# A change to a kernel

A Trainium2 kernel in raw Bass. Each change is traced through the code before it is run; then its result is given, and at the end why.

## The inputs

From the reference program:

~~~python
D_MODEL = 1024
BATCH = 1
SEQ = 256
DEPTH = 1
DEC_BATCH = 8
DEC_SEQ = 8
PAST_LEN = 2048
PAGE_SIZE = 128
GLA_HEADS = 4
GLA_DK = D_MODEL // 8
GLA_DV = D_MODEL // 4
GLA_KEY = GLA_HEADS * GLA_DK
GLA_VAL = GLA_HEADS * GLA_DV
GATE_RANK = 16
GATE_NORMALIZER = 16.0
GLA_CHUNK = 64
RMS_EPS = 1e-6
POOL_GROUPS = 4
POOL_WIDTH = D_MODEL // 2
POOL_GC = POOL_WIDTH // POOL_GROUPS
POOL_WINDOWS = (2, 4, 8, 16)
POOL_WMAX = 16
POOL_BUF = POOL_WMAX - 1
N_EXPERTS = 32
TOP_K = 4
D_FF = D_MODEL
SWIGLU_LIMIT = 7.0
GLU_ALPHA = 1.702
MOE_BLOCK = 128
LN_EPS = 1e-5
DEEPNORM_ALPHA = (2.0 * DEPTH) ** 0.25
DEEPNORM_BETA = (8.0 * DEPTH) ** -0.25
IN_SIZES = (GLA_KEY, GLA_KEY, GLA_VAL, GATE_RANK, GLA_VAL, POOL_WIDTH, D_MODEL, D_MODEL)
N_IN = sum(IN_SIZES)
kernel_name = 'gla_pool_gated_moe_deepnorm_step'
~~~

The reference program's inputs, by name, type and shape:

~~~text
x_prompt: float32 [1, 256, 1024]
x_sample: float32 [8, 8, 1024]
state_gla: float32 [1, 8, 4, 128, 256]
state_pool: float32 [1, 8, 15, 512]
w_in: float32 [1, 1024, 5648]
w_gk2: float32 [1, 16, 512]
b_gk: float32 [1, 512]
gla_norm_w: float32 [1, 256]
w_branch_gla: float32 [1, 1024, 1024]
w_pool_grp: float32 [1, 4, 128, 128]
pool_scale: float32 [1, 512]
w_branch_pool: float32 [1, 512, 1024]
b_gates: float32 [1, 2048]
w_out: float32 [1, 1024, 1024]
ln1_g: float32 [1, 1024]
ln1_b: float32 [1, 1024]
w_router: float32 [1, 1024, 32]
b_router: float32 [1, 32]
w_gu: float32 [1, 32, 1024, 2048]
b_gu: float32 [1, 32, 2048]
w_down: float32 [1, 32, 1024, 1024]
b_down: float32 [1, 32, 1024]
ln2_g: float32 [1, 1024]
ln2_b: float32 [1, 1024]
~~~

## The kernel

This version passes the check below. Parts that the changes do not touch are left out, as marked.

~~~python
from contextlib import ExitStack
import concourse.bass as bass
from concourse import mybir
D = 1024
KC = D // 128
NP, B, L = 256, 8, 8
NS = B * L
NT = NP + NS
HEADS, DK, DV = 4, 128, 256
C = 64
PBUF = 15
WMAX = 16
# ... lines 13 to 15 left out
RANKS = 24
ALPHA = 2.0 ** 0.25
LIMIT, GLU_ALPHA = 7.0, 1.702
# ... lines 19 to 33 stand in the diff
EXP_UNITS = UP_UNITS + DOWN_UNITS
# ... lines 35 to 41 stand in the diff
               + [("kvs", h, i) for i in range(4)] + [("ga", 2 * h), ("ga", 2 * h + 1), ("rms", h)]]
            + [("u", i) for i in range(4)] + [("ba", i) for i in range(8)]
# ... lines 44 to 49 left out
NO = {p: n for n, p in enumerate(PRODUCTS)}
# ... lines 51 to 59 left out
PERIOD = 4
CST = {}
# ... lines 62 to 66 left out
def constants():
# ... lines 68 to 70 left out
    def put(name, value):
        at, n = CST[name]
# ... lines 73 to 91 left out
NID = NE * (PASSES - 1)
XT = 0
QR = 2560
# ... lines 95 to 100 stand in the diff
VR = 10240
KLT = 13312
OT = 14848
# ... lines 104 to 109 left out
CONST = 26624
BGU = CONST + NCST
COLS = BGU + 512
DEC = COLS + 32
BR = DEC + 48
MISC = BR + 32
ARENA = MISC + 64
# ... lines 117 to 139 left out
MORE_SLOTS = 18432
def build(nc, x_p, x_s, state_gla, state_pool, w_in, w_gk2, b_gk, gla_norm_w, w_bgla, w_grp, pool_scale,
# ... lines 142 to 147 left out
    ACT = mybir.ActivationFunctionType
    ds = bass.ds
# ... lines 150 to 157 stand in the diff
        ps = [ctx.enter_context(nc.psum_tensor(f"bank{i}", [128, 512], f32)) for i in range(8)]
        def reg(at, n, *dims, p=128, p0=0):
            v = ar[p0:p0 + p, at:at + n]
            if len(dims) == 1:
                v = v.rearrange("p (a b) -> p a b", a=dims[0])
            if len(dims) == 2:
                v = v.rearrange("p (a b c) -> p a b c", a=dims[0], b=dims[1])
            return v
        def cst(name, p=128, n=None):
# ... lines 167 to 173 stand in the diff
        ke = reg(KE, HEADS * NT, HEADS)
        bb = reg(BB, HEADS * NT, HEADS)
        ee = reg(EE, HEADS * NT, HEADS)
        xr = reg(VR, 3 * D, 3)
        v = xr
        klt = reg(KLT, 3 * 512, 3)
        ot = reg(OT, 8 * NT, 8)
# ... lines 181 to 187 left out
        ss_st = [reg(SS, B * DV, B), reg(SO, B * DV, B)]
        gs = reg(G, 8 * NT, 8)
# ... lines 190 to 196 stand in the diff
        spb = reg(SP, 512, p=B * PBUF)
        wgrp = reg(SP + 512, 512, 4)
# ... lines 199 to 203 left out
        wlr = reg(KE, KC * 16, KC)
        wgk2 = ar[0:16, KE + 128:KE + 640]
        lrt = ar[0:16, KE + 640:KE + 960]
        rows = ar[0:26, KE + 960:KE + 1088]
# ... lines 208 to 211 left out
        cols = reg(COLS, 26)
# ... lines 213 to 246 left out
        filled = [sem(f"slot{i}_filled") for i in range(SLOTS)]
        bank_full = [sem(f"bank{i}_full") for i in range(8)]
        bank_free = [sem(f"bank{i}_free") for i in range(8)]
        x_in = sem("x_in")
        cst_in = sem("cst_in")
        small_in = sem("small_in")
        bgu_in = sem("bgu_in")
        starts_in = sem("starts_in")
        ss_in = [sem(f"ss_in{i}") for i in range(HEADS)]
        x_again = sem("x_again")
        late_in = sem("late_in")
        ln1_in = sem("ln1_in")
        ln2_in = sem("ln2_in")
        stored_s = sem("stored_s")
# ... lines 261 to 267 stand in the diff
        soft_ready = sem("soft_ready")
        diff_ready = sem("diff_ready")
        exp_ready = sem("exp_ready")
        qk_in = sem("qk_in")
# ... lines 272 to 281 left out
        ot_ready = sem("ot_ready")
# ... lines 283 to 288 left out
        pg_ready = sem("pg_ready")
# ... lines 290 to 325 left out
        def full(name):
            n = NO[name]
            return bank_full[n % 8], n // 8 + 1
        def freed(name):
            return bank_free[NO[name] % 8]
        def bank(name):
            return ps[NO[name] % 8]
        def unit_landed(kind, i):
            n = UNIT_NO[(kind, i)]
# ... lines 335 to 347 stand in the diff
            return filled[s], value if m is None else m * (16 * PERIOD * EXP_UNITS // SLOTS) + value
# ... lines 349 to 364 stand in the diff
            return view[:, :, NP:NT].rearrange("p h (c i) -> p h c i", i=L)
        block = ctx.enter_context(nc.Block())
        @block.sync
        def _(sp):
            for t, (t0, n) in enumerate(TILES):
# ... lines 370 to 383 stand in the diff
                if kind in COL0:
                    src = w_in[0, :, COL0[kind] + 256 * i:COL0[kind] + 256 * (i + 1)]
                    sp.dma_start(dst.rearrange("p (c n) -> p c n", c=KC),
                                 src.rearrange("(c p) n -> p c n", p=128)).then_inc(filled[n % RING], 16)
                elif kind == "bb":
                    src = w_bpool[0, :, 512 * i:512 * (i + 1)]
                    sp.dma_start(dst.rearrange("p (c n) -> p c n", c=4),
                                 src.rearrange("(c p) n -> p c n", p=128)).then_inc(filled[n % RING], 16)
                else:
                    w = w_bgla if kind == "ba" else w_out
                    src = w[0, :, 256 * i:256 * (i + 1)]
                    sp.dma_start(dst.rearrange("p (c n) -> p c n", c=KC),
                                 src.rearrange("(c p) n -> p c n", p=128)).then_inc(filled[n % RING], 16)
            def load_unit(is_up, e, j, pos):
                s = POSITIONS[pos]
                dst = slot_view(pos)
                if is_up:
                    src = w_gu[0, ds(e, 1), j * 128:(j + 1) * 128, :].rearrange("e p n -> p (e n)")
                    sp.dma_start(dst, src).then_inc(filled[s], 16)
                else:
                    src = w_down[0, ds(e, 1), j * 256:(j + 1) * 256, :].rearrange("e (c p) n -> p (e c) n", p=128)
                    sp.dma_start(dst.rearrange("p (c n) -> p c n", c=2), src).then_inc(filled[s], 16)
            def next_unit(n, m=None):
                was_up, e, j = unit_at(n - SLOTS)
                count = e * (UP_UNITS if was_up else DOWN_UNITS) + j + 1
                if m is not None:
                    count = m * (PERIOD * (UP_UNITS if was_up else DOWN_UNITS)) + count
                sp.wait_ge(up_used if was_up else down_used, count)
                is_up, e, j = unit_at(n)
                load_unit(is_up, e if m is None else m * PERIOD + e, j, n % SLOTS)
            sp.wait_ge(stored_s, 16 * HEADS)
            sp.wait_ge(stored_p, 16 * HEADS)
            sp.wait_ge(po_ready, 5)
            sp.wait_ge(stored, 16 * 2)
# ... lines 418 to 424 stand in the diff
                next_unit(n)
            with sp.Fori(0, (NE - 3) // PERIOD) as loop:
# ... lines 427 to 431 left out
            sp.wait_ge(lists_ready, 1)
            count = sp.value_load(n_later[0:1, 0:1], min_val=0, max_val=RANKS)
            with sp.If(count > 0):
                with sp.Fori(0, count) as b:
                    e = sp.value_load(later[0:1, 1, ds(b, 1)], min_val=0, max_val=NE - 1)
                    sp.wait_ge(down_used, b * DOWN_UNITS + NE * DOWN_UNITS)
# ... lines 438 to 447 left out
        def _(pool):
            pool.dma_start(bgu_rows, b_gu[0, :, :]).then_inc(bgu_in, 16)
            pool.dma_start(starts, c_starts).then_inc(starts_in, 16)
            pool.dma_start(brt, b_router[0:1, :].broadcast_to([128, NE])).then_inc(starts_in, 16)
# ... lines 452 to 456 left out
            for h in range(HEADS):
                pool.wait_ge(sp_ready, 4 * (h + 1))
                pool.dma_start(ngp[0, 0, h, :, :], sp_st[:, h % 2, 3, :]).then_inc(stored_p, 16)
                pool.wait_ge(ss_ready, h + 1)
                pool.dma_start(ngs[0, :, h, :, :].rearrange("b d v -> d b v"), ss_st[h % 2]).then_inc(stored_s, 16)
# ... lines 462 to 471 stand in the diff
            pool.dma_start(wgrp, w_grp[0, :, :, :].rearrange("g c d -> c g d")).then_inc(late_in, 16)
            pool.dma_start(wrt, w_router[0, :, :].rearrange("(c p) n -> p c n", p=128)).then_inc(late_in, 16)
            pool.dma_start(nps[0, :, 0:PBUF - L, :], state_pool[0, :, L:PBUF, :]).then_inc(stored, 16)
            pool.wait_ge(pool_out_ready, 2)
            pool.dma_start(npp[0, 0, :, :], pool_out_p).then_inc(stored, 16)
# ... lines 477 to 482 stand in the diff
            pool.dma_start(lists, c_lists).then_inc(late_in, 16)
            pool.wait_ge(*full(("lg", 1)))
            pool.dma_start(bdn_rows, b_down[0, :, :]).then_inc(bgu_in, 16)
            pool.dma_start(ln2[0], ln2_g[0:1, :].broadcast_to([128, D])).then_inc(ln2_in, 16)
            pool.dma_start(ln2[1], ln2_b[0:1, :].broadcast_to([128, D])).then_inc(ln2_in, 16)
            pool.wait_ge(stored, 16 * 2)
        @block.tensor
        def _(pe):
            mm = nc.tensor.matmul
            def claim(name):
                n = NO[name]
# ... lines 494 to 509 stand in the diff
            for c in range(KC):
                o = claim(("xt", c))
                for t, (t0, n) in enumerate(TILES):
                    last = nc.tensor.transpose(o[:, t0:t0 + n], xr[0:n, t, c * 128:(c + 1) * 128], ident[0:n, 0:n])
                last.then_inc(full(("xt", c))[0], 1)
            pe.wait_ge(xt_ready, KC)
# ... lines 516 to 524 stand in the diff
            weights_times("q", 0, xt)
# ... lines 526 to 538 left out
            def tokens_times(kind, j, t, acts):
                w = unit(kind, j).rearrange("p (c n) -> p c n", c=KC)
                t0 = TILES[t][0]
                o = claim((kind, j, t))
                for c in range(KC):
                    last = mm(o[:, 0:256], acts[c][:, t0:t0 + 128], w[:, c, :], start=c == 0, stop=c == KC - 1)
                last.then_inc(full((kind, j, t))[0], 1)
            def samples_times(kind, s, acts, counted=None):
                name = (kind + "s", s)
                o = claim(name)
                for c in range(KC):
                    if counted is not None:
                        pe.wait_ge(counted, c + 1)
                    for side in range(2):
                        w = unit(kind, 2 * s + side).rearrange("p (c n) -> p c n", c=KC)
# ... lines 554 to 566 stand in the diff
                for h in range(HEADS):
                    last = mm(o[0:n, h * n:(h + 1) * n], ke[:, h, t0:t0 + n], qe[:, h, t0:t0 + n], start=True, stop=True)
# ... lines 569 to 577 left out
            for h in range(HEADS):
# ... lines 579 to 596 left out
                for vc in range(2):
                    o = outs[vc]
                    f0 = h * DV + vc * 128
# ... lines 600 to 608 left out
                for i in range(4):
# ... lines 610 to 613 left out
                    last.then_inc(full(("kvs", h, i))[0], 1)
# ... lines 615 to 618 left out
                for vc in range(2):
                    last = mm(o[:, 0:NT], cst("ones"), sq[:, vc, :], start=vc == 0, stop=vc == 1)
# ... lines 621 to 629 stand in the diff
                last = nc.tensor.transpose(o[:, g * 120:(g + 1) * 120], spb[:, g * 128:(g + 1) * 128],
# ... lines 631 to 644 left out
            for g in range(4):
                pe.wait_ge(po_ready, g + 2)
                o = claim(("grp", g))
# ... lines 648 to 654 stand in the diff
                    pe.wait_ge(h_ready, h_count + half)
                    o = claim(("ht", t, half))
                    for c in range(4):
                        f0 = (4 * half + c) * 128
                        last = nc.tensor.transpose(o[:, c * n:(c + 1) * n], hrow[0:n, t, f0:f0 + 128], ident[0:n, 0:n])
                    last.then_inc(full(("ht", t, half))[0], 1)
# ... lines 661 to 665 left out
            for j in range(4):
                pe.wait_ge(*unit_landed("out", j))
# ... lines 668 to 735 left out
            def scatter(pair, blocks):
                pe.wait_ge(res_ready, blocks)
                pe.wait_ge(slot_ready, pair + 1)
                for i in range(6):
                    t, half = i // 2, i % 2
# ... lines 741 to 793 left out
            count = pe.value_load(n_later[0:1, 0:1], min_val=0, max_val=RANKS)
# ... lines 795 to 806 left out
        def _(act):
            A = nc.scalar.activation
            steps = [0]
            def link(ins):
# ... lines 811 to 862 stand in the diff
                    act.wait_ge(*full(("o", h, vc)))
                    A(sq[:, vc, :], bank(("o", h, vc))[:, 0:NT], ACT.Square).then_inc(sq_ready, 1)
                    A(ot[:, 2 * h + vc, :], bank(("o", h, vc))[:, 0:NT], ACT.Copy).then_inc(freed(("o", h, vc)), 1)
                for i in (2 * h, 2 * h + 1):
# ... lines 867 to 872 stand in the diff
                A(rms, bank(("rms", h))[:, 0:NT], ACT.Sqrt, bias=eps_rms, scale=1.0 / DV)\
# ... lines 874 to 907 stand in the diff
                    act.wait_ge(*full(("ht", t, half)))
                    A(ot[:, 4 * half:4 * half + 4, t0:t0 + n],
                      bank(("ht", t, half))[:, 0:4 * n].rearrange("p (c n) -> p c n", n=n), ACT.Copy)\
                        .then_inc(ht_ready, 1)
            for i, t in enumerate(ORDER):
                n = TILES[t][1]
                act.wait_ge(var_ready, i + 1)
                A(rstd[0:n], mv[0:n, 1:2], ACT.Sqrt, bias=eps_ln[0:n]).then_inc(std_ready, 1)
                turned_h(t)
                act.wait_ge(ht_ready, 2 * i + 2)
                for half in range(2):
                    act.sem_inc(freed(("ht", t, half)), 1)
# ... lines 920 to 961 left out
            count = act.value_load(n_later[0:1, 0:1], min_val=0, max_val=RANKS)
# ... lines 963 to 970 left out
            for t, (t0, n) in enumerate(TILES):
                act.wait_ge(var_ready, t + 4)
                A(rstd[0:n], mv[0:n, 1:2], ACT.Sqrt, bias=eps_ln[0:n]).then_inc(std_ready, 1)
        @block.vector
        def _(dve):
            V = nc.vector
            steps = [0]
            def link(ins):
# ... lines 979 to 995 stand in the diff
                    .then_inc(freed(("gk", i)), 1)
# ... lines 997 to 1002 stand in the diff
            link(V.tensor_tensor_scan(reg(EE, HEADS * NT), starts, reg(BB, HEADS * NT), 0.0, ALU.mult, ALU.add))
            for t, n in ((0, C), (1, L)):
                cum, dif, rest = by_chunk(ee, t), by_chunk(bb, t), by_chunk(bl, t)
                shape = list(cum.shape)
# ... lines 1007 to 1012 stand in the diff
            V.tensor_tensor(ke[:, :, :], ke[:, :, :], k[:, :, :], ALU.mult).then_inc(qk_ready, 1)
            V.tensor_tensor(q[:, :, :], q[:, :, :], eb[:, :, :], ALU.mult).then_inc(qk_ready, 1)
            V.tensor_tensor(k[:, :, :], k[:, :, :], bl[:, :, :], ALU.mult).then_inc(qk_ready, 1)
# ... lines 1016 to 1021 stand in the diff
                dve.wait_ge(*full(("a", t)))
                m = cst("pmask" if t < 2 else "smask", p=n).bitcast(i32)
                for h in range(HEADS):
                    last = V.copy_predicated(at_[0:n, t, h * n:(h + 1) * n], m, bank(("a", t))[0:n, h * n:(h + 1) * n])
                last.then_inc(at_ready, 1)
            dve.wait_ge(at_ready, 3)
            for t in range(3):
                dve.sem_inc(freed(("a", t)), 1)
            dve.wait_ge(klt_ready, 3)
            dve.wait_ge(*full(("kt", 2)))
            for h in range(HEADS):
                if h:
                    dve.wait_ge(*full(("kvs", h - 1, 3)))
# ... lines 1035 to 1039 left out
                for c in range(4):
                    name = ("kv", h, c % 2)
                    src = bank(name)[:, (c // 2) * DV:(c // 2 + 1) * DV]
                    dve.wait_ge(*full(name))
                    if c == 0:
                        V.tensor_copy(sp_st[:, h % 2, 0, :], src).then_inc(sp_ready, 1)
                    else:
                        dve.wait_ge(sp_ready, 4 * h + c)
                        V.scalar_tensor_tensor(sp_st[:, h % 2, c, :], sp_st[:, h % 2, c - 1, :], dec[:, h, c:c + 1],
                                               src, ALU.mult, ALU.add).then_inc(sp_ready, 1)
                dve.wait_ge(sp_ready, 4 * h + 4)
                dve.sem_inc(freed(("kv", h, 0)), 1)
                dve.sem_inc(freed(("kv", h, 1)), 1)
                for i in (2 * h, 2 * h + 1):
                    dve.wait_ge(*full(("g", i)))
# ... lines 1055 to 1060 stand in the diff
                    ins = V.scalar_tensor_tensor(ss_st[h % 2][:, b, :], ss_st[h % 2][:, b, :], dec[:, h, 4 + b:5 + b],
                                                 bank(name)[:, (b % 2) * DV:(b % 2 + 1) * DV], ALU.mult, ALU.add)
                    if b % 2:
                        ins.then_inc(freed(name), 1)
                for i in range(4):
# ... lines 1066 to 1071 stand in the diff
                    dve.wait_ge(freed(("o", h, vc)), NO[("o", h, vc)] // 8 + 1)
                    i = 2 * h + vc
                    dve.wait_ge(freed(("g", i)), NO[("g", i)] // 8 + 1)
                    last = V.scalar_tensor_tensor(ot[:, i, :], ot[:, i, :], cols[:, 20 + vc:21 + vc], rms,
                                                  ALU.mult, ALU.mult)
                link(last)
# ... lines 1078 to 1088 stand in the diff
            dve.wait_ge(u_ready, 4)
            dve.wait_ge(freed(("pb",)), NO[("pb",)] // 8 + 1)
# ... lines 1091 to 1098 left out
            for g in range(4):
                cp, cs = up_pad[:, g, :], us_pad[:, g, :, :]
                lo = 0
# ... lines 1102 to 1109 left out
                at = CST["rcnt"][0] + CONST + 16 * g
                link(V.tensor_tensor(win[(g + 1) % 2][0][:, 0:16], cp[:, PBUF:PBUF + 16], ar[:, at:at + 16], ALU.mult))
                V.tensor_tensor(po[:, g, 0:16], win[(g + 1) % 2][0][:, 0:16], up_pad[:, g, PBUF:PBUF + 16], ALU.subtract)
                V.scalar_tensor_tensor(po[:, g, 16:NP], cp[:, PBUF + 16:], w, up_pad[:, g, PBUF + 16:], ALU.mult,
                                       ALU.subtract)
# ... lines 1115 to 1120 stand in the diff
                ins = V.tensor_tensor(gb[:, i, :], gb[:, i, :], bank(("bb", i))[:, 0:NT], ALU.mult)
                ins.then_inc(freed(("bb", i)), 1)
                dve.wait_ge(freed(("bb", i)), NO[("bb", i)] // 8 + 1)
                V.tensor_tensor(ga[i], ga[i], gb[:, i, :], ALU.add).then_inc(merged, 1)
            dve.wait_ge(x_again, 48)
            normed = [0]
            def stats(src, n, half):
                V.bn_stats(st6[0:n, half, :], src[:, half * 512:(half + 1) * 512]).then_inc(ln_step, 1)
                normed[0] += 1
            def layer_norm(src, dst, n, count, done, gain, bias):
                dve.wait_ge(ln_step, normed[0])
                V.bn_aggr(mv[0:n], st6[0:n, :, :]).then_inc(var_ready, 1)
                dve.wait_ge(var_ready, count)
# ... lines 1134 to 1218 left out
            def add_pieces(pair):
                for i in range(6):
                    t, half = i // 2, i % 2
# ... lines 1222 to 1273 left out
            for r in range(RANKS // 8):
                src = found[:, (r % 2) * NID:(r % 2 + 1) * NID]
# ... lines 1276 to 1298 left out
            count = dve.value_load(n_later[0:1, 0:1], min_val=0, max_val=RANKS)
# ... lines 1300 to 1324 left out
def kernel(**inputs):
# ... lines 1326 to 1333 left out
    for name, a in named:
        arrays[f"in_{name}"] = a
        args.append(nc.dram_tensor(f"in_{name}", a.shape, _mybir.dt.from_np(a.dtype), kind="ExternalInput").ap())
    for i, shape in enumerate(OUTPUTS):
        args.append(nc.dram_tensor(f"out_{i}", shape, _mybir.dt.float32, kind="ExternalOutput").ap())
# ... lines 1339 to 1341 left out
~~~

## The check

Each version is built for the chip and then run in the instruction-level simulator with its race detector on. The run must end, and the outputs must be finite and agree with the reference within bounds. A version can fail by a data race, a semaphore race, a deadlock, NaN or inf, wrong values, a read of memory that it has not written, or a refusal by the build. The simulator fills memory that was never written with NaN and refuses most reads of bytes that still belong to an earlier tile. The race detector takes semaphore waits and drains, with what follows from them, as order. Queue order serves between TensorE's matmuls and transposes, except in the row-tile case below; on another engine it does not order a compute instruction's write after an earlier compute instruction's read, whatever the distance. It also counts as data races, when nothing orders them, two engines on one PSUM bank and 32-partition quadrant, reads included; two matmuls from different row tiles of one tiling mode into one bank and quadrant; and two Pool instructions in which different Q7 cores both read or both write the same 16 partitions, the cores being counted from each operand's start partition. A wait on an engine's compute instruction covers its earlier compute instructions. Most reads of SBUF or PSUM bytes last written under another tensor's name are refused, padding included.

## Change 1, to the kernel above

~~~diff
--- before.py
+++ after.py
@@ -19,15 +19,19 @@
 RMS_EPS, LN_EPS = 1e-6, 1e-5
 TILES = [(0, 128), (128, 128), (256, 64)]
 ORDER = (2, 0, 1)
-RING = 12
+RING = 8
+HIGH = 8
+XLOW = 10
 MORE = 4
-SLOTS = RING + MORE
+MORE_AT = 12
+SLOTS = MORE_AT + MORE
 UNIT = 2048
 MIX_UNITS = ([("k", i) for i in range(2)] + [("q", i) for i in range(2)] + [("v", i) for i in range(4)]
              + [(kind, i) for i in range(4) for kind in ("g", "ga")]
              + [("u", i) for i in range(2)] + [("ba", i) for i in range(4)] + [("gb", i) for i in range(4)]
              + [("bb", i) for i in range(2)]
              + [("out", i) for i in range(4)])
+NSPLIT = len(MIX_UNITS) - 4
 UNIT_NO = {u: n for n, u in enumerate(MIX_UNITS)}
 NMIX = len(MIX_UNITS)
 UP_UNITS, DOWN_UNITS = KC, KC // 2
@@ -35,7 +39,7 @@
 COL0 = {"q": 0, "k": 512, "v": 1024, "lr": 2048, "g": 2064, "u": 3088, "ga": 3600, "gb": 4624}
 PRODUCTS = ([("xt", i) for i in range(KC)] + [("k", i) for i in range(4)] + [("lr",), ("cols",)] + [("q", 0)]
             + [("gk", i) for i in range(4)] + [("q", i) for i in range(1, 4)] + [("bgt",)]
-            + [x for s in range(2) for x in [("v", j, t) for j in (2 * s, 2 * s + 1) for t in range(2)] + [("vs", s)]]
+            + [("v", j, t) for j in range(4) for t in range(3)]
             + [("a", t) for t in range(3)] + [("kt", t) for t in range(3)]
             + [x for h in range(HEADS) for x in
                [("kv", h, 0), ("kv", h, 1), ("o", h, 0), ("o", h, 1), ("g", 2 * h), ("g", 2 * h + 1)]
@@ -95,6 +99,7 @@
 KR = 3840
 QE = 5120
 KE = 6400
+WLR = 7680
 BB = 7680
 EE = 8960
 GA2 = 9216
@@ -150,8 +155,12 @@
     with ExitStack() as ctx:
         def sem(name):
             return ctx.enter_context(nc.semaphore(name))
+        f32r = mybir.dt.float32r
+        with nc.sbuf_tensor("arena_r", [128, ARENA], f32r) as ar_r, \
+                nc.sbuf_tensor("ring_r", [128, MORE_AT, UNIT], f32r) as ring_r:
+            pass
         ar = ctx.enter_context(nc.sbuf_tensor("arena", [128, ARENA], f32))
-        ring = ctx.enter_context(nc.sbuf_tensor("ring", [128, RING, UNIT], f32))
+        ring = ctx.enter_context(nc.sbuf_tensor("ring", [128, MORE_AT, UNIT], f32))
         top_idx = ctx.enter_context(nc.sbuf_tensor("top_idx", [128, 8], u32))
         later = ctx.enter_context(nc.sbuf_tensor("later", [1, 2, RANKS], i32))
         n_later = ctx.enter_context(nc.sbuf_tensor("n_later", [1, 8], i32))
@@ -167,7 +176,13 @@
             at, full = CST[name]
             return ar[0:p, CONST + at:CONST + at + (n or full)]
         ident = cst("ident")
-        xt = reg(XT, KC * NT, KC)
+        def reg_r(at, n, dim):
+            return ar_r[:, at:at + n].rearrange("p (a b) -> p a b", a=dim)
+        xt = (reg_r(XT, KC * NT, KC),
+              ring_r[:, XLOW:XLOW + 2, :].rearrange("p s n -> p (s n)")[:, 0:KC * NT].rearrange("p (a b) -> p a b", a=KC))
+        wlr_parts = (reg_r(WLR, KC * 128, KC), reg_r(WLR + KC * 128, KC * 128, KC))
+        o_parts = (reg_r(VR, 8 * NT, 8), reg_r(OT, 8 * NT, 8))
+        pg = (reg_r(QR, 4 * NT, 4), reg_r(XT, 4 * NT, 4))
         q = reg(QR, HEADS * NT, HEADS)
         k = reg(KR, HEADS * NT, HEADS)
         qe = reg(QE, HEADS * NT, HEADS)
@@ -190,7 +205,6 @@
         ga = [reg(QE + (2 + i) * NT, NT) if i < 6 else reg(GA2 + (i - 6) * NT, NT) for i in range(8)]
         gb = reg(OT, 8 * NT, 8)
         klm = reg(KR, B * DK, B, p=NS)
-        pg = reg(QR, 4 * NT, 4)
         po = reg(KR, 4 * NT, 4)
         up_pad = reg(BB, 4 * (PBUF + NP), 4)
         us_pad = reg(KLT, 4 * B * (PBUF + L), 4, B)
@@ -261,7 +275,15 @@
         stored_p = sem("stored_p")
         stored = sem("stored")
         y_stored = sem("y_stored")
+        xt_high = sem("xt_high")
         xt_ready = sem("xt_ready")
+        wlr_high = sem("wlr_high")
+        wlr_ready = sem("wlr_ready")
+        high_ready = sem("high_ready")
+        split_ready = sem("split_ready")
+        o_high = sem("o_high")
+        o_split = sem("o_split")
+        pg_high = sem("pg_high")
         cols_ready = sem("cols_ready")
         lr_ready = sem("lr_ready")
         z_ready = sem("z_ready")
@@ -335,13 +357,41 @@
             return filled[n % RING], 16 * (n // RING + 1)
         def unit(kind, i):
             return ring[:, UNIT_NO[(kind, i)] % RING, :]
-        POSITIONS = [RING + i for i in range(MORE)] + [(NMIX + i) % RING for i in range(RING)]
+        LAST = {}
+        for kind, i in MIX_UNITS:
+            if kind == "v":
+                LAST[(kind, i)] = ("v", i, 2)
+            elif kind == "out":
+                LAST[(kind, i)] = (kind, i, 1)
+            elif kind == "bb":
+                LAST[(kind, i)] = (kind, 4 * i + 3)
+            else:
+                LAST[(kind, i)] = (kind, 2 * i + 1)
+        AFTER = {}
+        for n, (kind, i) in enumerate(MIX_UNITS[:NSPLIT - 2]):
+            for half in range(2):
+                if kind == "v":
+                    p = ("v", i, 2)
+                else:
+                    p = (kind, 2 * i + half)
+                AFTER.setdefault(p, []).append((n + 2, half))
+        def parts(n):
+            chunks = 4 if MIX_UNITS[n][0] == "bb" else KC
+            return [x.rearrange("p (c n) -> p c n", c=chunks)
+                    for x in (ring[:, n % RING, :], ring_r[:, HIGH + n % 2, :], ring_r[:, n % RING, :])]
+        def half_of(view, half):
+            n = view.shape[2] // 2
+            return view[:, :, half * n:(half + 1) * n]
+        POSITIONS = ([MORE_AT + i for i in range(MORE)] + [XLOW, XLOW + 1] + [(NMIX + i) % RING for i in range(4)]
+                     + [HIGH, HIGH + 1] + [(NMIX + i) % RING for i in range(4, 8)])
+        FREE_AFTER = ([None] * MORE + [("gb", 7)] * 2 + [LAST[u] for u in MIX_UNITS[-8:-4]] + [LAST[("bb", 1)]] * 2
+                      + [LAST[u] for u in MIX_UNITS[-4:]])
         MIX_FILLS = [len(range(s, NMIX, RING)) if s < RING else 0 for s in range(SLOTS)]
         def slot_view(pos):
             s = POSITIONS[pos]
-            if s < RING:
+            if s < MORE_AT:
                 return ring[:, s, :]
-            return reg(MORE_SLOTS + (s - RING) * UNIT, UNIT)
+            return reg(MORE_SLOTS + (s - MORE_AT) * UNIT, UNIT)
         def landed(n, m=None):
             s = POSITIONS[n % SLOTS]
             value = 16 * (MIX_FILLS[s] + n // SLOTS + 1)
@@ -349,16 +399,6 @@
         def landed_later(pos, b):
             s = POSITIONS[pos]
             return filled[s], b * 16 + 16 * (MIX_FILLS[s] + NE * EXP_UNITS // SLOTS + 1)
-        LAST = {}
-        for kind, i in MIX_UNITS:
-            if kind == "v":
-                LAST[(kind, i)] = ("vs", i // 2)
-            elif kind == "out":
-                LAST[(kind, i)] = (kind, i, 1)
-            elif kind == "bb":
-                LAST[(kind, i)] = (kind, 4 * i + 3)
-            else:
-                LAST[(kind, i)] = (kind, 2 * i + 1)
         def by_chunk(view, t):
             if t == 0:
                 return view[:, :, 0:NP].rearrange("p h (c i) -> p h c i", i=C)
@@ -370,14 +410,15 @@
                 src = x_p[0, t0:t0 + n, :] if t < 2 else x_s.rearrange("b s d -> (b s) d")
                 sp.dma_start(xr[0:n, t, :], src).then_inc(x_in, 16)
             sp.dma_start(ar[:, CONST:CONST + NCST], c_cols).then_inc(cst_in, 16)
-            sp.dma_start(wlr, w_in[0, :, COL0["lr"]:COL0["lr"] + 16].rearrange("(c p) n -> p c n", p=128))\
-                .then_inc(small_in, 16)
-            sp.dma_start(wgk2, w_gk2[0, :, :]).then_inc(small_in, 16)
-            at = 0
-            for vec, n in ((b_gates, 16), (b_gk, 4), (gla_norm_w, 2), (pool_scale, 4)):
-                sp.dma_start(rows[at:at + n, :], vec[0, :].rearrange("(c p) -> c p", p=128)).then_inc(small_in, 16)
-                at += n
             for n, (kind, i) in enumerate(MIX_UNITS):
+                if n == 1:
+                    sp.dma_start(wlr, w_in[0, :, COL0["lr"]:COL0["lr"] + 16].rearrange("(c p) n -> p c n", p=128))\
+                        .then_inc(small_in, 16)
+                    sp.dma_start(wgk2, w_gk2[0, :, :]).then_inc(small_in, 16)
+                    at = 0
+                    for vec, count in ((b_gates, 16), (b_gk, 4), (gla_norm_w, 2), (pool_scale, 4)):
+                        sp.dma_start(rows[at:at + count, :], vec[0, :].rearrange("(c p) -> c p", p=128)).then_inc(small_in, 16)
+                        at += count
                 if n >= RING:
                     sp.wait_ge(*full(LAST[MIX_UNITS[n - RING]]))
                 dst = ring[:, n % RING, :]
@@ -418,7 +459,7 @@
             sp.wait_ge(late_in, 16 * (3 + B))
             for n in range(SLOTS):
                 if n >= MORE:
-                    sp.wait_ge(*full(LAST[MIX_UNITS[NMIX - RING + n - MORE]]))
+                    sp.wait_ge(*full(FREE_AFTER[n]))
                 load_unit(*unit_at(n), n)
             first = UNIT_SEQ[(True, 3, 0)]
             for n in range(SLOTS, first):
@@ -462,10 +503,6 @@
                 if h < 2:
                     pool.wait_ge(stored_s, 16 * (h + 1))
                     load_states(h + 2)
-            pool.wait_ge(*full(("kvs", 3, 3)))
-            for t, (t0, n) in enumerate(TILES):
-                src = x_p[0, t0:t0 + n, :] if t < 2 else x_s.rearrange("b s d -> (b s) d")
-                pool.dma_start(xr[0:n, t, :], src).then_inc(x_again, 16)
             pool.wait_ge(stored_p, 16 * 4)
             pool.wait_ge(stored_s, 16 * 4)
             pool.dma_start(spb, state_pool[0, :, :, :].rearrange("b r c -> (b r) c")).then_inc(late_in, 16)
@@ -477,6 +514,10 @@
             for b in range(B):
                 pool.dma_start(nps[0, b, PBUF - L:PBUF, :], pool_out_s[b * L:(b + 1) * L, :]).then_inc(late_in, 16)
             pool.wait_ge(late_in, 16 * (3 + B))
+            pool.wait_ge(*full(("ba", 7)))
+            for t, (t0, n) in enumerate(TILES):
+                src = x_p[0, t0:t0 + n, :] if t < 2 else x_s.rearrange("b s d -> (b s) d")
+                pool.dma_start(xr[0:n, t, :], src).then_inc(x_again, 16)
             pool.wait_ge(*full(("grp", 3)))
             pool.dma_start(ln1[0], ln1_g[0:1, :].broadcast_to([128, D])).then_inc(ln1_in, 16)
             pool.dma_start(ln1[1], ln1_b[0:1, :].broadcast_to([128, D])).then_inc(ln1_in, 16)
@@ -494,16 +535,21 @@
                 if n >= 8:
                     pe.wait_ge(bank_free[n % 8], n // 8)
                 return ps[n % 8]
-            def weights_times(kind, i, rhs, chunks=KC, cols_per_unit=2, between=None):
-                w = unit(kind, i // cols_per_unit).rearrange("p (c n) -> p c n", c=chunks)
-                if i % cols_per_unit == 0:
-                    pe.wait_ge(*unit_landed(kind, i // cols_per_unit))
+            THREE = ((0, 0), (0, 1), (1, 0))
+            def split(n, half):
+                pe.wait_ge(split_ready, 2 * n + half + 1)
+            def weights_times(kind, i, rhs, chunks=KC, per_unit=2, between=None):
+                n = UNIT_NO[(kind, i // per_unit)]
+                w = parts(n)[1:]
+                split(n, (i % per_unit) * 2 // per_unit)
                 o = claim((kind, i))
-                f0 = (i % cols_per_unit) * 128
+                f0 = (i % per_unit) * 128
                 for c in range(chunks):
                     if between is not None:
                         between(c)
-                    last = mm(o[:, 0:NT], w[:, c, f0:f0 + 128], rhs[:, c, :], start=c == 0, stop=c == chunks - 1)
+                    for a, b in THREE:
+                        last = mm(o[:, 0:NT], w[a][:, c, f0:f0 + 128], rhs[b][:, c, :],
+                                  start=c == 0 and a + b == 0, stop=c == chunks - 1 and a == 1)
                 last.then_inc(full((kind, i))[0], 1)
             pe.wait_ge(cst_in, 16)
             pe.wait_ge(x_in, 48)
@@ -516,9 +562,12 @@
             for i in range(4):
                 weights_times("k", i, xt)
             pe.wait_ge(small_in, 16 * 6)
+            pe.wait_ge(wlr_ready, 1)
             o = claim(("lr",))
             for c in range(KC):
-                last = mm(o[0:16, 0:NT], wlr[:, c, :], xt[:, c, :], start=c == 0, stop=c == KC - 1)
+                for a, b in THREE:
+                    last = mm(o[:, 0:NT], wlr_parts[a][:, c, :], xt[b][:, c, :],
+                              start=c == 0 and a + b == 0, stop=c == KC - 1 and a == 1)
             last.then_inc(full(("lr",))[0], 1)
             o = claim(("cols",))
             nc.tensor.transpose(o[:, 0:26], rows, ident[0:26, 0:26]).then_inc(full(("cols",))[0], 1)
@@ -554,13 +603,18 @@
                         last = mm(o[side * NS:(side + 1) * NS, 0:256], acts[c][:, NP:NT], w[:, c, :],
                                   start=c == 0, stop=c == KC - 1)
                 last.then_inc(full(name)[0], 1)
-            xt_chunks = [xt[:, c, :] for c in range(KC)]
-            for s in range(2):
-                for j in (2 * s, 2 * s + 1):
-                    pe.wait_ge(*unit_landed("v", j))
-                    for t in range(2):
-                        tokens_times("v", j, t, xt_chunks)
-                samples_times("v", s, xt_chunks)
+            for j in range(4):
+                n = UNIT_NO[("v", j)]
+                w = parts(n)[1:]
+                split(n, 1)
+                for t in range(3):
+                    t0 = (0, 128, NT - 128)[t]
+                    o = claim(("v", j, t))
+                    for c in range(KC):
+                        for a, b in THREE:
+                            last = mm(o[:, 0:256], xt[a][:, c, t0:t0 + 128], w[b][:, c, :],
+                                      start=c == 0 and a + b == 0, stop=c == KC - 1 and a == 1)
+                    last.then_inc(full(("v", j, t))[0], 1)
             pe.wait_ge(qk_ready, 4)
             for t, (t0, n) in enumerate(TILES):
                 o = claim(("a", t))
@@ -621,9 +675,9 @@
                 last.then_inc(full(("rms", h))[0], 1)
             for i in range(4):
                 weights_times("u", i, xt)
-            pe.wait_ge(ot_ready, HEADS)
+            pe.wait_ge(o_split, 2)
             for i in range(8):
-                weights_times("ba", i, ot)
+                weights_times("ba", i, o_parts)
             pe.wait_ge(late_in, 48)
             o = claim(("pb",))
             for g in range(4):
@@ -648,7 +702,7 @@
                 mm(o[:, 0:NT], wgrp[:, g, :], po[:, g, :], start=True, stop=True).then_inc(full(("grp", g))[0], 1)
             pe.wait_ge(pg_ready, 4)
             for i in range(8):
-                weights_times("bb", i, pg, chunks=4, cols_per_unit=4)
+                weights_times("bb", i, pg, chunks=4, per_unit=4)
             def turn_h(t, h_count, ht_count):
                 t0, n = TILES[t]
                 for half in range(2):
@@ -811,52 +865,70 @@
                 steps[0] += 1
                 ins.then_inc(act_step, 1)
                 act.wait_ge(act_step, steps[0])
+            def high_part(n, half):
+                act.wait_ge(filled[n % RING], 16 * (n // RING + 1))
+                raw, hi, _ = parts(n)
+                A(half_of(hi, half), half_of(raw, half), ACT.Copy).then_inc(high_ready, 1)
+            def high_after(p):
+                act.wait_ge(*full(p))
+                for n, half in AFTER.get(p, ()):
+                    high_part(n, half)
+            for c in range(KC):
+                act.wait_ge(*full(("xt", c)))
+                A(xt[0][:, c, :], bank(("xt", c))[:, 0:NT], ACT.Copy).then_inc(xt_high, 1)
+                if c == 3:
+                    high_part(0, 0)
+            high_part(0, 1)
+            act.wait_ge(small_in, 16 * 6)
+            A(wlr_parts[0].rearrange("p c (r n) -> p c r n", n=16), wlr.unsqueeze(2).broadcast_to([128, KC, 8, 16]), ACT.Copy)                .then_inc(wlr_high, 1)
+            high_part(1, 0)
+            high_part(1, 1)
+            for i in range(4):
+                act.wait_ge(*full(("k", i)))
+                A(k[:, i, :], bank(("k", i))[:, 0:NT], ACT.Copy).then_inc(freed(("k", i)), 1)
+                high_after(("k", i))
             act.wait_ge(*full(("lr",)))
             A(lrt, bank(("lr",))[0:16, 0:NT], ACT.Copy).then_inc(lr_ready, 1)
             act.wait_ge(lr_ready, 1)
             act.sem_inc(freed(("lr",)), 1)
             for i in range(4):
-                act.wait_ge(*full(("k", i)))
-                A(k[:, i, :], bank(("k", i))[:, 0:NT], ACT.Copy).then_inc(freed(("k", i)), 1)
+                act.wait_ge(*full(("q", i)))
+                A(q[:, i, :], bank(("q", i))[:, 0:NT], ACT.Copy, scale=float(DK) ** -0.5)\
+                    .then_inc(freed(("q", i)), 1)
+                high_after(("q", i))
+            act.sem_inc(qk_in, 1)
             act.wait_ge(z_ready, 1)
             link(A(ee[:, :, :], ee[:, :, :], ACT.Exp, scale=-1.0))
             A(ee[:, :, :], ee[:, :, :], ACT.Ln, bias=1.0).then_inc(soft_ready, 1)
-            for i in range(4):
-                act.wait_ge(*full(("q", i)))
-                A(q[:, i, :], bank(("q", i))[:, 0:NT], ACT.Copy, scale=float(DK) ** -0.5)\
-                    .then_inc(freed(("q", i)), 1)
-            act.sem_inc(qk_in, 1)
+            act.wait_ge(xt_ready, KC)
+            def keep_v(j):
+                for t, (t0, n) in enumerate(TILES):
+                    act.wait_ge(*full(("v", j, t)))
+                    A(v[0:n, t, j * 256:(j + 1) * 256], bank(("v", j, t))[128 - n:, 0:256], ACT.Copy)\
+                        .then_inc(freed(("v", j, t)), 1)
+                high_after(("v", j, 2))
+            keep_v(0)
             act.wait_ge(diff_ready, 1)
             A(qe[:, :, :], bb[:, :, :], ACT.Exp, scale=1.0 / 16).then_inc(exp_ready, 1)
             A(ke[:, :, :], bb[:, :, :], ACT.Exp, scale=-1.0 / 16).then_inc(exp_ready, 1)
             A(eb[:, :, :], ee[:, :, :], ACT.Exp, scale=1.0 / 16).then_inc(exp_ready, 1)
             A(bl[:, :, :], bl[:, :, :], ACT.Exp, scale=1.0 / 16).then_inc(exp_ready, 1)
-            act.wait_ge(xt_ready, KC)
-            for s in range(2):
-                for j in (2 * s, 2 * s + 1):
-                    for t in range(2):
-                        act.wait_ge(*full(("v", j, t)))
-                        A(v[:, t, j * 256:(j + 1) * 256], bank(("v", j, t))[:, 0:256], ACT.Copy)\
-                            .then_inc(freed(("v", j, t)), 1)
-                act.wait_ge(*full(("vs", s)))
-                for side in range(2):
-                    j = 2 * s + side
-                    last = A(v[0:NS, 2, j * 256:(j + 1) * 256], bank(("vs", s))[side * NS:(side + 1) * NS, 0:256],
-                             ACT.Copy)
-                last.then_inc(freed(("vs", s)), 1)
+            for j in range(1, 4):
+                keep_v(j)
             for t, (t0, n) in enumerate(TILES):
                 act.wait_ge(*full(("kt", t)))
                 A(klt[0:n, t, :], bank(("kt", t))[0:n, :], ACT.Copy).then_inc(klt_ready, 1)
             act.wait_ge(klt_ready, 3)
             for t in range(3):
                 act.sem_inc(freed(("kt", t)), 1)
-            for name in PRODUCTS[NO[("v", 0, 0)]:NO[("vs", 1)] + 1]:
+            for name in PRODUCTS[NO[("v", 0, 0)]:NO[("v", 3, 2)] + 1]:
                 act.wait_ge(freed(name), NO[name] // 8 + 1)
             act.sem_inc(v_ready, 1)
             for h in range(HEADS):
                 for i in (2 * h, 2 * h + 1):
                     act.wait_ge(*full(("g", i)))
                     A(gs[:, i, :], bank(("g", i))[:, 0:NT], ACT.Sigmoid).then_inc(sig_ready, 1)
+                    high_after(("g", i))
                 if h:
                     act.wait_ge(*full(("rms", h - 1)))
                 for vc in range(2):
@@ -867,6 +939,7 @@
                     act.wait_ge(*full(("ga", i)))
                     A(ga[i], bank(("ga", i))[:, 0:NT], ACT.Sigmoid, bias=cols[:, i:i + 1])\
                         .then_inc(freed(("ga", i)), 1)
+                    high_after(("ga", i))
                 act.wait_ge(*full(("rms", h)))
                 if h:
                     act.wait_ge(ot_ready, h)
@@ -874,34 +947,37 @@
                     .then_inc(freed(("rms", h)), 1)
             act.wait_ge(freed(("ga", 7)), NO[("ga", 7)] // 8 + 1)
             act.sem_inc(ga_ready, 1)
+            act.wait_ge(ot_ready, HEADS)
+            for half in range(2):
+                A(o_parts[0][:, 4 * half:4 * half + 4, :], ot[:, 4 * half:4 * half + 4, :], ACT.Copy).then_inc(o_high, 1)
             act.wait_ge(pads_zero, 1)
             for i in range(4):
                 act.wait_ge(*full(("u", i)))
                 A(up_pad[:, i, PBUF:], bank(("u", i))[:, 0:NP], ACT.Copy)
                 A(us_pad[:, i, :, PBUF:], bank(("u", i))[:, NP:NT].rearrange("p (b s) -> p b s", s=L), ACT.Copy)\
                     .then_inc(u_ready, 1)
+                high_after(("u", i))
             act.wait_ge(u_ready, 4)
             for i in range(4):
                 act.sem_inc(freed(("u", i)), 1)
+            for i in range(8):
+                high_after(("ba", i))
             for name, dst, n in ((("up",), pool_out_p, PBUF), (("us",), pool_out_s, NS)):
                 act.wait_ge(*full(name))
                 A(dst, bank(name)[0:n, :], ACT.Copy).then_inc(pool_out_ready, 1)
             act.wait_ge(pool_out_ready, 2)
             for name in (("up",), ("us",)):
                 act.sem_inc(freed(name), 1)
-            act.wait_ge(*full(("ba", 7)))
             for i in range(8):
                 act.wait_ge(*full(("gb", i)))
                 A(gb[:, i, :], bank(("gb", i))[:, 0:NT], ACT.Sigmoid, bias=cols[:, 8 + i:9 + i])\
                     .then_inc(freed(("gb", i)), 1)
+                high_after(("gb", i))
             act.sem_inc(gb_ready, 1)
             for g in range(4):
                 act.wait_ge(*full(("grp", g)))
-                A(pg[:, g, :], bank(("grp", g))[:, 0:NT], ACT.Copy, scale=cols[:, 22 + g:23 + g])\
-                    .then_inc(pg_ready, 1)
-            act.wait_ge(pg_ready, 4)
-            for g in range(4):
-                act.sem_inc(freed(("grp", g)), 1)
+                A(pg[0][:, g, :], bank(("grp", g))[:, 0:NT], ACT.Copy, scale=cols[:, 22 + g:23 + g])\
+                    .then_inc(pg_high, 1)
             def turned_h(t):
                 t0, n = TILES[t]
                 for half in range(2):
@@ -979,17 +1055,39 @@
                 steps[0] += 1
                 ins.then_inc(dve_step, 1)
                 dve.wait_ge(dve_step, steps[0])
+            def low_part(n, half):
+                dve.wait_ge(high_ready, 2 * n + half + 1)
+                raw, hi, lo = parts(n)
+                V.tensor_tensor(half_of(lo, half), half_of(raw, half), half_of(hi, half), ALU.subtract)\
+                    .then_inc(split_ready, 1)
+            def low_after(p):
+                for n, half in AFTER.get(p, ()):
+                    low_part(n, half)
             V.memset(eps_rms, RMS_EPS)
             V.memset(eps_ln, LN_EPS)
             for c in range(KC):
                 dve.wait_ge(*full(("xt", c)))
-                V.tensor_copy(xt[:, c, :], bank(("xt", c))[:, 0:NT]).then_inc(xt_ready, 1)
+                dve.wait_ge(xt_high, c + 1)
+                V.tensor_tensor(xt[1][:, c, :], bank(("xt", c))[:, 0:NT], xt[0][:, c, :], ALU.subtract)\
+                    .then_inc(xt_ready, 1)
+                if c == 3:
+                    low_part(0, 0)
+            low_part(0, 1)
+            dve.wait_ge(wlr_high, 1)
+            V.tensor_tensor(wlr_parts[1].rearrange("p c (r n) -> p c r n", n=16),
+                            wlr.unsqueeze(2).broadcast_to([128, KC, 8, 16]),
+                            wlr_parts[0].rearrange("p c (r n) -> p c r n", n=16), ALU.subtract).then_inc(wlr_ready, 1)
             dve.wait_ge(xt_ready, KC)
             for c in range(KC):
                 dve.sem_inc(freed(("xt", c)), 1)
+            low_part(1, 0)
+            low_part(1, 1)
+            for i in range(4):
+                low_after(("k", i))
             dve.wait_ge(*full(("cols",)))
             V.tensor_copy(cols, bank(("cols",))[:, 0:26]).then_inc(freed(("cols",)), 1)
             dve.wait_ge(freed(("cols",)), NO[("cols",)] // 8 + 1)
+            low_after(("q", 0))
             for i in range(4):
                 dve.wait_ge(*full(("gk", i)))
                 V.tensor_scalar(bb[:, i, :], bank(("gk", i))[:, 0:NT], cols[:, 16 + i:17 + i], None, ALU.add)\
@@ -997,6 +1095,8 @@
             for i in range(4):
                 dve.wait_ge(freed(("gk", i)), NO[("gk", i)] // 8 + 1)
             V.scalar_tensor_tensor(ee[:, :, :], bb[:, :, :], -1.0, bb[:, :, :], ALU.mult, ALU.max).then_inc(z_ready, 1)
+            for i in range(1, 4):
+                low_after(("q", i))
             dve.wait_ge(soft_ready, 1)
             link(V.scalar_tensor_tensor(bb[:, :, :], bb[:, :, :], 0.0, ee[:, :, :], ALU.min, ALU.subtract))
             dve.wait_ge(starts_in, 32)
@@ -1007,6 +1107,7 @@
                 V.tensor_tensor(dif, cum, cum[:, :, :, n // 2:n // 2 + 1].broadcast_to(shape), ALU.subtract)
                 last = V.tensor_tensor(rest, cum[:, :, :, n - 1:n].broadcast_to(shape), cum, ALU.subtract)
             last.then_inc(diff_ready, 1)
+            low_after(("v", 0, 2))
             dve.wait_ge(exp_ready, 4)
             dve.wait_ge(qk_in, 1)
             V.tensor_tensor(qe[:, :, :], qe[:, :, :], q[:, :, :], ALU.mult).then_inc(qk_ready, 1)
@@ -1016,6 +1117,8 @@
             V.tensor_copy(dec[:, :, 0:4].rearrange("p h (c a) -> p h c a", a=1), by_chunk(eb, 0)[:, :, :, C - 1:C])
             link(V.tensor_copy(dec[:, :, 4:12].rearrange("p h (c a) -> p h c a", a=1), by_chunk(eb, 1)[:, :, :, L - 1:L]))
             link(V.memset(reg(BB, 1536), 0.0))
+            for j in range(1, 4):
+                low_after(("v", j, 2))
             dve.wait_ge(*full(("bgt",)))
             V.tensor_copy(reg(BGU, 512), bank(("bgt",))[:, :]).then_inc(freed(("bgt",)), 1)
             for t, (t0, n) in enumerate(TILES):
@@ -1055,6 +1158,7 @@
                     dve.wait_ge(sig_ready, i + 1)
                     V.tensor_tensor(gs[:, i, :], gs[:, i, :], bank(("g", i))[:, 0:NT], ALU.mult)\
                         .then_inc(freed(("g", i)), 1)
+                    low_after(("g", i))
                 dve.wait_ge(*full(("kvs", h, 3)))
                 for b in range(B):
                     name = ("kvs", h, b // 2)
@@ -1066,6 +1170,8 @@
                     name = ("kvs", h, i)
                     dve.wait_ge(freed(name), NO[name] // 8 + 1)
                 dve.sem_inc(ss_ready, 1)
+                for i in (2 * h, 2 * h + 1):
+                    low_after(("ga", i))
                 dve.wait_ge(freed(("rms", h)), NO[("rms", h)] // 8 + 1)
                 link(V.reciprocal(rms, rms))
                 for vc in range(2):
@@ -1078,11 +1184,18 @@
                 V.tensor_tensor(ot[:, 2 * h:2 * h + 2, :], ot[:, 2 * h:2 * h + 2, :], gs[:, 2 * h:2 * h + 2, :],
                                 ALU.mult).then_inc(ot_ready, 1)
             V.memset(up_pad[:, :, 0:PBUF], 0.0).then_inc(pads_zero, 1)
+            for half in range(2):
+                dve.wait_ge(o_high, half + 1)
+                V.tensor_tensor(o_parts[1][:, 4 * half:4 * half + 4, :], ot[:, 4 * half:4 * half + 4, :],
+                                o_parts[0][:, 4 * half:4 * half + 4, :], ALU.subtract).then_inc(o_split, 1)
+            for i in range(4):
+                low_after(("u", i))
             dve.wait_ge(ga_ready, 1)
             for i in range(8):
                 dve.wait_ge(*full(("ba", i)))
                 V.tensor_tensor(ga[i], ga[i], bank(("ba", i))[:, 0:NT], ALU.mult)\
                     .then_inc(freed(("ba", i)), 1)
+                low_after(("ba", i))
             dve.wait_ge(*full(("pb",)))
             V.tensor_copy(us_pad[:, :, :, 0:PBUF].rearrange("p g b r -> p (g b) r"),
                           bank(("pb",))[:, 0:480].rearrange("p (g r) -> p g r", r=PBUF)).then_inc(freed(("pb",)), 1)
@@ -1115,6 +1228,17 @@
                 V.scalar_tensor_tensor(po[:, g, NP:NT].rearrange("p (b s) -> p b s", s=L), cs[:, :, PBUF:], w,
                                        us_pad[:, g, :, PBUF:], ALU.mult, ALU.subtract).then_inc(po_ready, 1)
                 dve.wait_ge(po_ready, g + 2)
+                low_after(("gb", g))
+            for i in range(4, 8):
+                low_after(("gb", i))
+            for g in range(4):
+                dve.wait_ge(*full(("grp", g)))
+                dve.wait_ge(pg_high, g + 1)
+                V.scalar_tensor_tensor(pg[1][:, g, :], bank(("grp", g))[:, 0:NT], cols[:, 22 + g:23 + g], pg[0][:, g, :],
+                                       ALU.mult, ALU.subtract).then_inc(pg_ready, 1)
+            dve.wait_ge(pg_ready, 4)
+            for g in range(4):
+                dve.sem_inc(freed(("grp", g)), 1)
             dve.wait_ge(gb_ready, 1)
             for i in range(8):
                 dve.wait_ge(*full(("bb", i)))
~~~

### Trace

1. The diff, hunk by hunk.
- Constants: RING 12→8, HIGH=8, XLOW=10, MORE_AT=12, SLOTS=16, NSPLIT=28.
- PRODUCTS: the v stretch becomes 12 products `("v", j, t)`, where it was 8 plus two `vs`. Bank numbers shift from there.
- WLR=7680 is added. Names `arena_r` and `ring_r` (f32r) are allocated and dropped, then `arena` and `ring` take their place.
- Views: `xt`, `wlr_parts`, `o_parts` and `pg` become (high, low) pairs.
- Semaphores: xt_high, wlr_high, wlr_ready, high_ready, split_ready, o_high, o_split, pg_high.
- `AFTER`, `parts`, `half_of`, `POSITIONS` and `FREE_AFTER` are added or rewritten; `LAST` moves.
- SP: the small loads move behind unit 0; expert loads wait on FREE_AFTER.
- Pool: x_again moves behind full(("ba", 7)).
- PE: three matmuls per chunk, with waits on split_ready; v in three tiles; `o_split` and `o_parts` for ba.
- ACT: high parts, k/q/v copies in a new order, `o_parts[0]`, `pg[0]`.
- DVE: low parts placed between the old steps, `xt[1]`, `wlr_parts[1]`, `o_parts[1]`, `pg[1]`.

2. Names and memory. `arena_r` and `ring_r` should overlay `arena` and `ring`, having the same sizes in the same order. Does any read use a name other than the writer's? The raw unit is written by DMA as `ring` and read as `ring`; high and low are written and read by matmul as `ring_r`. The low part goes over the raw half only after `low_part` waits for `high_ready`, so ACT has read that half already. `wlr_parts` fills 7680..9728 as `arena_r`; bb (7680..8960) and ee (8960..10240) are later written in full as `arena` before they are read. DVE reaches bb after full(gk), behind lr on PE. This closes.

3. First stage. `xt` chunk c: ACT reads bank c and increments xt_high; DVE waits `xt_high, c + 1`, then reads the same bank. The two reads are therefore ordered. DVE's subtract has one PSUM input and one SBUF input, which the Trainium skill's PSUM page allows. The banks are freed after xt_ready 8. Is anything circular? `high_part(0, 0)` needs only filled[0]≥16, and small_in is issued after unit 0. No cycle.

4. Order of splits. PE waits for split_ready ≥ 2n+half+1, so DVE must produce units in sequence. Units are k 0-1, q 2-3, v 4-7, g/ga 8-15, u 16-17, ba 18-21, gb 22-25, bb 26-27. AFTER gives k→2,3; q→4,5; v 0→6, v 1→7, v 2→8, v 3→9; g and ga→10..17; u→18,19; ba→20..23; gb→24..27. DVE and ACT walk these in the same order, so the counts agree.

5. Product numbers and banks, by hand: xt 0-7, k 8-11, lr 12, cols 13, q0 14, gk 15-18, q1-q3 19-21, bgt 22. Then v: (0,0)=23, (0,1)=24, (0,2)=25, (1,0)=26, (1,1)=27, (1,2)=28, (2,0)=29, (2,1)=30, (2,2)=31, (3,0)=32, (3,1)=33, (3,2)=34. `claim` waits `bank_free[n % 8], n // 8`.
- q1, n=19, bank 3: needs 2, from xt3 and k3. Both are given.
- q3, n=21, bank 5: needs xt5 and cols. DVE frees cols after `low_after(("k", i))`, which needs only k. Given.
- v(0,0), n=23, bank 7: needs xt7 and gk0, which DVE frees once its k and q0 low parts are done. Given.

6. Does v unit 0 reach its split? `split(4, 1)` needs split_ready 10, made in DVE's `low_after(("q", 1))`. That needs ACT's high part after q1, which ACT now does before `z_ready`. PE issues q1 behind gk, and gk needs lr_ready, which ACT gives after k. Closed. v 1 (unit 5) comes from q2 and q3, also before v. v 2 (unit 6) needs split_ready 14, from `low_after(("v", 0, 2))`; ACT's keep_v(0) stands ahead of `diff_ready`, so this is met too.

7. Banks of the v products:
- n=26, bank 2: earlier user gk3 (18), freed by DVE.
- n=27, bank 3: q1. n=28, bank 4: q2. n=29, bank 5: q3. All freed by ACT.
- n=30, v(2,1), bank 6: earlier users xt6 (6), q0 (14), bgt (22). The claim is bank_free[6] ≥ 3.

Who gives the third? Only `V.tensor_copy(reg(BGU, 512), bank(("bgt",))[:, :]).then_inc(freed(("bgt",)), 1)` on DVE. In the new DVE stream it stands behind
`for j in range(1, 4): low_after(("v", j, 2))`.

8. Can DVE pass that loop while PE waits at n=30? For j=1, AFTER gives (7,0) and (7,1), with high_ready 15 and 16. ACT makes these after full(("v", 1, 2)), n=28, which PE finishes. For j=2, AFTER[("v", 2, 2)] = [(8,0),(8,1)], because unit 6 is ("v", 2) and 6+2=8. `low_part(8, 0)` waits high_ready ≥ 17. ACT makes number 17 only in keep_v(2)'s `high_after(("v", 2, 2))`, behind `act.wait_ge(*full(("v", 2, 2)))`, n=31. PE increments that after v(2,1), n=30, whose claim is the one that waits. The cycle is PE at n=30 → DVE's bgt copy → DVE's wait for high_ready 17 → ACT at full v(2,1) and then full v(2,2) → PE.

9. Does something else feed bank_free[6] or high_ready? Increments on bank 6 before n=30 are those of n = 6, 14 and 22, one each: DVE's `sem_inc(freed(("xt", c)))`, ACT's q copy, and the bgt copy. Two have arrived; three are needed. high_ready by then is units 0-7 in two halves, 16 exactly, one short of 17. In the passing version v takes n=23..32 and DVE's bgt copy sits directly behind the memset of BB, with no wait on v in front, so bank 6 was freed there. All lines of this loop are printed.

10. Remaining places, briefly. A high slot is shared by units n and n+2, and `half_of` goes by chunk. Unit 24 (gb 2, 8 chunks of 256) has half 1 at flat columns 128..255, 384..511 and so on. Unit 26 (bb, 4 chunks of 512) has half 0 at 0..255, 512..767 and so on. `high_part(26, 0)` runs after full(("gb", 4)) and a load that waits only for ("ba", 1). Its write covers 128..255 of slot 8, which matmul ("gb", 5) still reads. Nothing printed orders ACT behind gb 5, so this would be a data race, with unit 27 against ("gb", 7) the same. It lies far beyond v(2,1).

11. `o_parts[0]` over v at VR: ACT waits ot_ready 4, which follows DVE's wait for ("kvs", 3, 3), so PE has read v. x_again over the same bytes waits ("ba", 7). `pg[1]` over XT is written after full(("grp", g)); where PE issues gb relative to grp is in left-out lines. Neither comes before the finding.

12. Weighing. The slot-8 overlap is a real unordered pair but is met only in the gb stage. The cycle of step 8 does not depend on timing: DVE cannot free bgt's bank before v 2 is complete, and v 2 needs that bank. It stops PE, ACT and DVE in the v stage of every run, before any output. Expected: a deadlock.

Verdict before the run: it deadlocks (chance of passing: 2 in 100).

### Result

The version deadlocked.

~~~text
DeadlockException: Deadlock detected!
simulate(): machine quiescent with 54 timeline(s) still parked — deadlock:
  core 0 I-1261: parked on SemWait { wait: SyncWait { sync_type: semaphore, id: 130, ant_name: Some("bank6_free"), wait_mode: sem_ge_imm, wait_value: Some(3), wait_reg: None }, receive_overhead_ns: 29 }
  core 0 I-1278: parked on Devic
~~~

## Trying a fix

Step 8 found it: `bank6_free` at 3 is the claim of `("v", 2, 1)`, n=30. The message is cut inside its second entry. The bgt copy has to precede the v loop. Step 10's slot-8 race, with its twin at unit 27, is mended too.

~~~diff
--- before.py
+++ after.py
@@ -374,5 +374,5 @@
                     p = ("v", i, 2)
                 else:
-                    p = (kind, 2 * i + half)
+                    p = (kind, 2 * i + (1 if MIX_UNITS[n + 2][0] == "bb" else half))
                 AFTER.setdefault(p, []).append((n + 2, half))
         def parts(n):
@@ -1118,8 +1118,8 @@
             link(V.tensor_copy(dec[:, :, 4:12].rearrange("p h (c a) -> p h c a", a=1), by_chunk(eb, 1)[:, :, :, L - 1:L]))
             link(V.memset(reg(BB, 1536), 0.0))
+            dve.wait_ge(*full(("bgt",)))
+            V.tensor_copy(reg(BGU, 512), bank(("bgt",))[:, :]).then_inc(freed(("bgt",)), 1)
             for j in range(1, 4):
                 low_after(("v", j, 2))
-            dve.wait_ge(*full(("bgt",)))
-            V.tensor_copy(reg(BGU, 512), bank(("bgt",))[:, :]).then_inc(freed(("bgt",)), 1)
             for t, (t0, n) in enumerate(TILES):
                 dve.wait_ge(*full(("a", t)))
~~~

DVE reaches the bgt copy after exp_ready 4, which needs no v product beyond ("v", 0, 2), so bank 6 gets its third increment. Both halves of units 26 and 27 now follow gb 5 and gb 7; the split order stays ascending. Recounted banks of the v, head and ba stages close in PRODUCTS order. The left-out placing of gb on PE and an unseen race remain the risk; passing is more likely than not. Chance of passing: 77 in 100.

The patched version passed the check.

The run confirms that the machine no longer stops and the check finds no race; the patched version was not run on a chip. Both hunks cure: the copy moves ahead of the loop, and half 0 of units 26 and 27 loses only an unsafe early start. By the count of step 8, standing the copy between j=1 and j=2 would also break the cycle. The second hunk was not run alone. The place of gb on PE stands in left-out lines, as the forecast says.

## Why change 1 failed

The deciding rule comes from the code: an in-order stream must not hold a bank's release behind a wait that needs the bank's next user. In the kernel before the change the copy followed the memset directly, with no v-dependent wait added between them. A chip would hang too: the Trainium skill's hang page lists unsatisfiable semaphore waits as a cause of hangs. No chip run is shown.

The trace in hindsight. The forecast was right. Step 8 decided it, resting on the product count of steps 5 and 7. Step 2's "should overlay" rests on how the builder places tensors, and step 11 leaves the order of gb and grp to left-out lines; the patched version's pass shows no fault in either. For `pg[1]` over XT the printed lines already give the order: DVE's `low_after(("gb", 7))` stands ahead of those writes and waits for a high part that ACT makes after full(("gb", 7)).

Step 10's second fault holds up by count: the two units cut the shared slot into halves differently, so half 0 of the later unit takes in bytes that a product of the earlier one still reads. The patched version ties both halves of a bb unit to the later product. The deadlock came first, so no run showed this race.

To carry over. When a change inserts waits into an engine's in-order stream or renumbers rotating banks, find for each later claim the instruction that frees its bank. Check that no wait ahead of that instruction depends on the claim itself.
